# A change to a kernel

A Trainium2 kernel in raw Bass. Each change is traced through the code before it is run; then its result is given, and at the end why.

## The inputs

From the reference program:

~~~python
D_MODEL = 1024
BATCH = 1
SEQ = 256
DEPTH = 2
D_FF = 2816
NORM_EPS = 1e-6
LRU_WIDTH = 512
LRU_HEADS = 8
LRU_HEAD_DIM = LRU_WIDTH // LRU_HEADS
LRU_CONV_WIDTH = 4
LRU_C = 8.0
MLA_HEADS = 8
QK_NOPE_DIM = 64
QK_ROPE_DIM = 32
V_HEAD_DIM = 64
Q_LORA_RANK = 384
KV_LORA_RANK = 256
ROPE_THETA = 10000.0
Q_BLOCK = 128
CONV_CH = 512
CONV_WIDTH = 31
N_BRANCH = 3
IN_A = 2 * LRU_WIDTH
IN_B = Q_LORA_RANK + KV_LORA_RANK + QK_ROPE_DIM
IN_C = 2 * CONV_CH
IN_G = N_BRANCH * D_MODEL
D_IN = IN_A + IN_B + IN_C + IN_G
MAX_POS_OFFSET = 4096
N_HEADS = 16
HEAD_DIM = 64
ATTN_WIDTH = N_HEADS * HEAD_DIM
DILATED_PATTERNS = ((128, 1), (512, 4), (2048, 16))
N_GROUPS = len(DILATED_PATTERNS)
FOX_Q_BLOCK = 128
ROT_DIM = HEAD_DIM // 4
ROPE_THETA_2 = 500000.0
D_FF_2 = -(-8 * D_MODEL // (3 * 256)) * 256
RMS_EPS = 1e-6
NEG_INF = -1e30
N_MIXERS = 2
N_A_LAYERS = (DEPTH + 1) // 2
N_B_LAYERS = DEPTH // 2
_drawn_inputs = setup_inputs
def setup_inputs(seed=0):
    out = dict(first_inputs(seed))
    for name, value in second_inputs(seed + 1).items():
        if name != "x":
            out[name + "_2"] = value
    return out
def setup_inputs(seed=0):
    import zlib
    import numpy as np
    out = dict(_drawn_inputs(seed))
    spreads = {}
    factors = {'ffn1_norm': 3.658,
     'mix_norm': 2.968,
     'lru_b_gate': 8.0,
     'q_norm': 8.0,
     'kv_norm': 8.0,
     'conv_ln_g': 3.847,
     'conv_ln_b': 3.898,
     'ffn2_norm': 4.258,
     'a_norm_2': 6.989,
     'b_norm_2': 6.551,
     'ffn_norm_2': 2.667,
     'final_norm_2': 2.667}
    for name, (base, spread) in spreads.items():
        noise = np.random.default_rng([zlib.crc32(name.encode()), seed]).standard_normal(out[name].shape)
        drawn = base * np.exp(spread * noise) if base else spread * noise
        out[name] = __import__('jax').numpy.asarray(drawn.astype(out[name].dtype))
    for name, factor in factors.items():
        out[name] = (out[name] * factor).astype(out[name].dtype)
    return out
~~~

## The kernel

This version passes the check below. Parts that the changes do not touch are left out, as marked.

~~~python
from contextlib import ExitStack
import numpy as np
import concourse.bass as bass
from concourse import mybir
F32, F32R, BF16, I32 = mybir.dt.float32, mybir.dt.float32r, mybir.dt.bfloat16, mybir.dt.int32
ACT, ALU = mybir.ActivationFunctionType, mybir.AluOpType
AX = mybir.AxisListType.X
P = 128
S, D, DEPTH = 256, 1024, 2
RB = S // P
KT = D // P
FF = 2816
UNITS = FF // 256
W = 512
SLOT = 2048
LRU, CONV, TAPS, LTAPS = 512, 512, 31, 4
QR, KVR, NOPE, ROPE, VD, MH = 384, 256, 64, 32, 64, 8
QK = NOPE + ROPE
HD, NH, GROUPS, ROT = 64, 16, 3, 16
CONV_DVE = 3
EPS = 1e-6
# ... lines 22 to 94 left out
KEYS = ("slot", "turn", "thi", "tdve", "tact", "x", "norm", "gain", "ffn", "unit", "udve", "uact", "mix", "head")
# ... lines 96 to 99 left out
        self.ffn_scale, self.layer = ffn_scale, layer
        self.first, self.final = first, final
        self.next, self.early = None, False
        self.by_residue = self.loads_final_gain = False
        self.slot, self.unit, self.udve, self.uact = at["slot"], at["unit"], at["udve"], at["uact"]
        self.turn, self.thi, self.tdve, self.tact = at["turn"], at["thi"], at["tdve"], at["tact"]
        self.x, self.norm, self.gain, self.ffn, self.mix, self.head = (at[k] for k in ("x", "norm", "gain", "ffn", "mix", "head"))
        self.ring, self.third = at["slot"] % 3, at["slot"] // 3
def bases():
    assert all(COUNTS[p].get("turn", 0) % 2 == 0 for p in COUNTS)
    at, phases = dict.fromkeys(KEYS, 0), []
# ... lines 111 to 115 left out
    for (before, b), (p, after) in zip(phases, phases[1:]):
        after.by_residue = p == "dil"
# ... lines 118 to 127 left out
CON = {}
for _n, _c in (("ident", P), ("invf", ROPE // 2), ("upper", P), ("mask_s", 2 * P), ("mask_d", RB * W), ("dcos", RB * ROT // 2), ("dsin", RB * ROT // 2)):
    CON[_n] = (sum(c for _, c in CON.values()), _c)
FIRST = CON["upper"][0]
NCON = sum(c for _, c in CON.values())
CHUNKS = [("pb0", W), ("pb1", QR + KVR + ROPE - W), ("g00", W), ("g01", W), ("g10", W), ("g11", W), ("g20", W), ("g21", W),
          ("y20", W), ("y21", W)]
def program(nc, w_stream, gains, vecs, gate_w, chunks, b_f, fins, consts, x_in, positions, out):
    ctx = ExitStack()
    with ctx:
        def sb(name, shape, dt=F32):
            return ctx.enter_context(nc.sbuf_tensor(name, shape, dt))
        def sem(name):
            return ctx.enter_context(nc.semaphore(name))
        raw = sb("raw", [P, 3, SLOT])
        whi = sb("whi", [P, 3, SLOT], F32R)
        wlo = sb("wlo", [P, 3, SLOT], F32R)
# ... lines 145 to 149 left out
        con = sb("con", [P, NCON])
        identb = sb("identb", [P, P], BF16)
        maskb = sb("maskb", [P, 2 * P + RB * W], BF16)
        ones = sb("ones", [P, P])
        mean_w = sb("mean_w", [P, P])
        vec = sb("vec", [P, NVEC])
        gain, gain_f = sb("gain", [P, KT]), sb("gain_f", [P, KT])
        small = sb("small", [P, 256])
        arena = sb("arena", [P, 22600])
# ... lines 159 to 163 left out
        ident = con_("ident")
# ... lines 165 to 168 left out
        ss, rs, rs8, ss4, rs4 = sm(2), sm(2), sm(2), sm(4), sm(4)
        mhalf, lsc, lexp, lt = sm(8), sm(4), sm(4), sm(20)
        negmax, den, rden = sm(32), sm(32), sm(32)
        posf, bf_bc = sm(2), sm(NH)
        rs_res, rs_f, ss8, ss_f = sm(2), sm(2), sm(8), sm(4)
        posi = sb("posi", [P, RB], I32)
        mcos, msin = sb("mcos", [P, RB, ROPE // 2]), sb("msin", [P, RB, ROPE // 2])
        ang = sb("ang", [P, 4, RB * ROPE // 2])
# ... lines 177 to 203 left out
        junk = arena[:, o_junk:o_junk + D]
        f_sg, f_h = region(o_mla, RB, 256), region(o_mla + 512, RB, 256)
        gfin = arena[:, o_g:o_g + D]
# ... lines 207 to 213 left out
        d_x = region(16384, RB, D)
# ... lines 215 to 219 left out
        x_o = region(15616, RB, D)
        x_lf = region(17664, 6, RB * NH)
        rscr = [region(o_junk + 256 * n, RB, MH, 16) for n in range(4)]
        loaded = [sem(f"loaded{r}") for r in range(3)]
        hi_done, lo_done, slot_used = sem("hi_done"), sem("lo_done"), sem("slot_used")
        turned, thi, tdve, tact = sem("turned"), sem("turn_hi"), sem("turn_dve"), sem("turn_act")
        x_done, ss_done, r_done = sem("x_done"), sem("ss_done"), sem("r_done")
        silu_done, h_row, ffn_out = sem("silu_done"), sem("h_row_done"), sem("ffn_out_in_psum")
        udve, uact = sem("unit_out_dve"), sem("unit_out_act")
# ... lines 229 to 235 stand in the diff
        pv_done, o_done, item_out = sem("pv_done"), sem("o_row_done"), sem("dil_item_out")
        rs_turned, rs_moved = sem("rs_by_residue_in_psum"), sem("rs_by_residue")
        gain_made, xg_done = sem("combined_gain"), sem("x_times_final_gain")
        lat_row, lat_ss, lat_r = sem("latent_row"), sem("latent_ss"), sem("latent_r")
        lam_dve, lam_act = sem("lambda_dve"), sem("lambda_act")
        pads, xpad_in, xa_done, gates_in, gates_out = sem("pads"), sem("xpad_in"), sem("xa_done"), sem("gates_in_psum"), sem("gates_out")
        tanh_done, sqrt_done, ya_f, ya_hi, ya_lo = (sem(n) for n in ("tanh_done", "sqrt_done", "ya_row", "ya_hi", "ya_lo"))
        sig_out, conv_done, mean_in, cent_done, sq_done, var_in, vare_done, rstd_done, cnorm_done, csilu_done, yc_hi, yc_lo = (
            sem(n) for n in ("glu_sig", "conv_done", "mean_in_psum", "centred", "sq_done", "var_in_psum", "var_eps",
                             "rstd_done", "conv_normed", "conv_silu", "yc_hi", "yc_lo"))
        rope_q, rope_k, conv_pool = sem("rope_q"), sem("rope_k"), sem("conv_pool")
        ix_done, scan_done = sem("i_times_x"), sem("scan_done")
        g_row_in, g_sig = sem("gate_row"), sem("gate_sig")
        merged_done = sem("merged_done")
        rot_done, fox_act, fox_dve, fox_pe, fox_ones = sem("rot_done"), sem("fox_act"), sem("fox_dve"), sem("fox_c_in_psum"), sem("fox_ones")
        stored, pool_waits = sem("stored"), sem("pool_waits")
        phases, _ = bases()
# ... lines 253 to 256 left out
        def run_phases(eng, phase):
            for p, b in phases:
                phase(p, b)
        def ring(b, i):
            return (b.ring + i) % 3
        def third(b, i):
            return b.third + (b.ring + i) // 3
        def product_in(eng, b, units, name):
            eng.wait_ge(slot_used, b.slot + units.slots_upto(name))
        def unit_products(eng, b, j):
            eng.wait_ge(slot_used, b.slot + (2 if isinstance(j, int) and j == 0 else j * 3 + 1))
        def gate_up(b, j):
            if isinstance(j, int) and j == 0:
# ... lines 270 to 276 stand in the diff
            if groups == 1:
                return psum[:, bank0 + h % 2, rb * P:rb * P + n]
            if rb == 0:
                return psum[:, {4: 4, 6: 5}[bank0], 0:n]
            first_bank = {4: 2, 6: 6}[bank0]
# ... lines 282 to 303 left out
        def dil_tiles(u, group):
            pair_, t, g = dil_chunks(u)[group[0]]
            first = "qk".index(t) * GROUPS + g
            return d_T[pair_ % 3][:, first:first + len(group)], [dil_chunks(u)[n][1] for n in group]
        def dil_out(tile):
            return (braT[:, 0, tile], braT[:, 1, tile]) if tile < 4 else (latT[:, 0, tile - 4], latT[:, 1, tile - 4])
        def over(ap, n):
# ... lines 311 to 321 stand in the diff
            sp.dma_start(gain_f[:], gains[sum("gain" in COUNTS[p] for p, _ in phases)]).then_inc(rest_in, 16)
            def load(b, i, more=0):
                sp.wait_ge(lo_done, b.slot + more + (i + 1))
                src = w_stream[bass.ds(b.slot + more + (i + 3), 1)].rearrange("a p n -> (a p) n")
                sp.dma_start(raw[:, ring(b, i)], src).then_inc(loaded[ring(b, i)], 16)
            def next_gain(b):
                sp.wait_ge(tdve, b.tdve + 4)
                src = gains[bass.ds(b.gain + 1, 1)].rearrange("a p n -> (a p) n")
                sp.dma_start(gain[:], src).then_inc(gain_in, 16)
            def ffn(b):
                for i in range(8):
                    load(b, i)
                if not b.final:
                    next_gain(b)
                if b.first:
                    sp.wait_ge(x_done, b.x + 4)
                    sp.dma_start(vec[:], vecs[bass.ds(b.layer, 1)].rearrange("a p n -> (a p) n")).then_inc(vec_in, 16)
                    sp.dma_start(arena[:, o_mla + 5120:o_mla + 6144],
                                 gate_w[bass.ds(b.layer, 1)].rearrange("a p n -> (a p) n")).then_inc(gw_in, 16)
                if b.loads_final_gain:
                    sp.wait_ge(x_done, b.x + 4)
                    sp.dma_start(gfin, fins[1 if b.final else 0].partition_broadcast(P)).then_inc(fin_in, 16)
                with sp.Fori(0, UNITS - 4 if b.final else UNITS - 3) as j:
                    for i in range(8, 11):
                        load(b, i, more=j * 3)
                load(b, 3 * UNITS - 4 if b.final else 3 * UNITS - 1)
            def mix(b):
                chunk_at = (0, 1, 2, 12, 14, 20, 22, 24, 26, 29)
                for i in range(COUNTS["mix"]["slot"]):
                    for c in range(len(CHUNKS)):
                        if chunk_at[c] == i:
                            if c >= 3:
                                sp.wait_ge(bias_used, b.mix * len(CHUNKS) + (c - 2))
                            cols = CHUNKS[c][1]
                            src = chunks[bass.ds(b.mix * len(CHUNKS) + c, 1), 0:cols].rearrange("a n -> (a n)")
                            sp.dma_start(bias[:, c % 3, 0:cols], src.partition_broadcast(P)).then_inc(bias_in[c % 3], 16)
# ... lines 358 to 360 left out
            def heads_mixer(p):
                def run(b):
                    for i in range(COUNTS[p]["slot"]):
                        if i == 8:
                            next_gain(b)
# ... lines 366 to 382 stand in the diff
                    if b.by_residue:
                        act.wait_ge(gain_made, 1)
                for n in (2 * half, 2 * half + 1):
                    act.wait_ge(turned, b.turn + n + 1)
                    for i in range(2):
                        ins = act.activation(in_order(b, xTh[:, 2 * n + i]), by_token(b, tbank(n)[:, i * S:(i + 1) * S]), ACT.Copy,
                                             scale=gain[:, 2 * n + i:2 * n + i + 1])
                    ins.then_inc(thi, 1)
            def squares(b):
                act.wait_ge(x_done, b.x + 4)
                for rb in range(RB):
                    act.activation(junk, x[:, rb], ACT.Square, accum_out=ss[:, rb:rb + 1]).then_inc(ss_done, 1)
# ... lines 395 to 412 left out
            def attention(b, heads, h0, groups, p_rows, p_cols, tail=lambda h: None):
                lag = buffers(groups)
                def turned_out(h):
# ... lines 416 to 418 left out
                    if groups == 1:
                        act.activation(p_cols[h % 2], psum[:, 6 + h % 2, 0:3 * P], ACT.Copy).then_inc(pt_act, 1)
                    else:
                        act.activation(p_cols[h % 2][:, 0:groups * P], turned_p(groups, h, 0), ACT.Copy).then_inc(pt_act, 1)
                for h in range(h0, h0 + heads):
                    for rb in range(RB):
# ... lines 425 to 427 left out
                        signal(act.activation(p_rows[h % 2][rb], scores(groups, h, rb), ACT.Exp, bias=negmax[:, 2 * h + rb:2 * h + rb + 1],
                                              accum_out=den[:, rb * NH + h:rb * NH + h + 1]), exp_done, groups, rb)
                        if rb == (0 if groups > 1 else 1) and h >= h0 + lag:
                            turned_out(h - lag)
                for h in range(h0 + heads - lag, h0 + heads):
                    turned_out(h)
                    tail(h)
            def unit_wait(b, plan, name):
# ... lines 436 to 442 stand in the diff
                split(b, 1)
                def silu(j):
                    unit_products(act, b, j)
                    for rb in range(RB):
                        act.activation(f_sg[:, rb], gate_up(b, j)[:, rb, 0:256], ACT.Silu, scale=rs[:, rb:rb + 1]).then_inc(silu_done, 1)
                def h_hi(j):
                    for rb in range(RB):
                        act.wait_ge(turned, b.turn + j * 2 + (5 + rb))
                        act.activation(h_of(b, j, 0)[:, :, rb * P:(rb + 1) * P], psum[:, 6 + rb, 0:256].rearrange("p (t s) -> p t s", s=P),
                                       ACT.Copy).then_inc(thi, 1)
                def unit(j, ahead=3):
                    split(b, -1, more=j * 3, thirds=j)
                    h_hi(j - 1)
                    split(b, 0, more=j * 3, thirds=j)
                    silu(j)
                    if ahead == 3:
# ... lines 459 to 464 stand in the diff
                if not b.final:
                    split(b, 3 * UNITS - 2)
                h_hi(UNITS - 1)
                if b.next and b.next.by_residue:
                    act.wait_ge(x_done, b.next.x + 2)
                    half_squares(0, 0)
                next_norm(b)
                if not b.final:
                    split(b, 3 * UNITS - 1)
# ... lines 474 to 476 left out
            def mix(b):
# ... lines 478 to 610 left out
            def dil(b):
# ... lines 612 to 640 left out
                def exp(i):
# ... lines 642 to 644 left out
                    act.activation(d_p[i % 2], psum[:, 4 + i % 2], ACT.Exp, bias=negmax[:, i:i + 1],
                                   accum_out=den[:, i:i + 1]).then_inc(exp_done, 1)
# ... lines 647 to 692 left out
            def fox(b):
# ... lines 694 to 709 left out
                def heads_out(t, dst, half):
                    for n in range(4 * half, 4 * half + 4, 2):
                        act.wait_ge(turned, b.turn + plan.place(f"{t}{n}") + 1)
                        act.activation(dst[0:HD + 2, 2 * n:2 * n + 2], tbank(plan.place(f"{t}{n}"))[0:HD + 2].rearrange("p (t s) -> p t s", s=S),
                                       ACT.Copy).then_inc(tact, 1)
                for t, row, dst, scale in (("q", x_q, x_qT, rs8), ("k", x_k, x_kT, rs)):
                    for n in range(2):
# ... lines 717 to 722 left out
                        if t == "q" and n == 0:
# ... lines 724 to 726 left out
                            act.activation(x_k[:, :, :, HD], c, ACT.Copy, scale=-1.0).then_inc(fox_act, 1)
# ... lines 728 to 730 left out
                upto(12)
                first_o = lambda n: hi_turns(b, plan, f"o{n}", xTh[:, 2 * n:2 * n + 2], at_=4 + n)
                attention(b, NH, 0, 1, x_p, x_pt, tail=lambda h: first_o(h - (NH - 2)))
                upto(13)
                for n in range(2, 4):
                    hi_turns(b, plan, f"o{n}", xTh[:, 2 * n:2 * n + 2])
# ... lines 737 to 749 stand in the diff
            def split(b, i, more=0):
# ... lines 751 to 756 stand in the diff
                    for i in range(2):
                        t = 2 * n + i
                        ins = STT(in_order(b, xTl[:, t]), by_token(b, tbank(n)[:, i * S:(i + 1) * S]), gain[:, t:t + 1],
                                  in_order(b, xTh[:, t].bitcast(F32)), ALU.mult, ALU.subtract)
                    ins.then_inc(tdve, 1)
            def lo_turns(b, plan, name, lo, hi, gains_=None, at_=None):
# ... lines 763 to 765 left out
                if gains_ is None:
                    TT(lo, src[:, 0:tiles * S].rearrange("p (t s) -> p t s", s=S), hi.bitcast(F32), ALU.subtract).then_inc(tdve, 1)
# ... lines 768 to 792 left out
            def residual(u0, scale, ready, quarters):
                for c, rb in quarters:
                    ready(c, rb)
                    xs = x[:, rb, c * W:(c + 1) * W]
                    STT(xs, pair(u0 + c)[:, rb], scale, xs, ALU.mult, ALU.add).then_inc(x_done, 1)
            def times_final_gain(c):
                dve.drain()
                for rb in range(RB):
                    cols = slice(c * W, (c + 1) * W)
# ... lines 802 to 805 left out
            def attention(b, heads, h0, groups, p_cols, o_rows, more=lambda h: None):
# ... lines 807 to 814 left out
                def o_out(h):
# ... lines 816 to 820 left out
                    for rb in range(RB):
                        scale = rden[:, rb * NH + h - 7:rb * NH + h + 1].unsqueeze(2).to_broadcast([P, 8, 64])
# ... lines 823 to 825 left out
                for h in range(h0, h0 + heads):
# ... lines 827 to 832 left out
                    more(h)
                    if h - output_lag(groups) >= h0 and (h - output_lag(groups) - h0) % 8 == 7:
                        o_out(h - output_lag(groups))
                for h in range(h0 + heads - lag, h0 + heads):
                    turned_out(h)
                more(h0 + heads)
                o_out(h0 + heads - 1)
            def unit_wait(b, plan, name):
# ... lines 841 to 847 stand in the diff
                def h_rows(j):
                    for rb in range(RB):
                        dve.wait_ge(silu_done, b.ffn * (2 * UNITS) + j * 2 + (rb + 1))
                        ins = STT(f_h[:, rb], gate_up(b, j)[:, rb, 256:512], rs[:, rb:rb + 1], f_sg[:, rb], ALU.mult, ALU.mult)
                    ins.then_inc(h_row, 1)
                def h_lo(j):
                    for rb in range(RB):
                        dve.wait_ge(thi, b.thi + j * 2 + (5 + rb))
                        rows = slice(rb * P, (rb + 1) * P)
                        TT(h_of(b, j, 1)[:, :, rows], psum[:, 6 + rb, 0:256].rearrange("p (t s) -> p t s", s=P),
                           h_of(b, j, 0)[:, :, rows].bitcast(F32), ALU.subtract).then_inc(tdve, 1)
                def unit(j, ahead=3):
                    split(b, -1, more=j * 3)
                    h_lo(j - 1)
                    split(b, 0, more=j * 3)
                    h_rows(j)
                    if ahead == 3:
                        split(b, 1, more=j * 3)
                h_rows(0)
                with dve.Fori(1, UNITS - 1) as j:
                    unit(j)
                unit(UNITS - 1, ahead=2)
                h_lo(UNITS - 1)
                if not b.final:
                    split(b, 3 * UNITS - 2)
                def ready(c, rb):
# ... lines 874 to 880 stand in the diff
                    times_final_gain(0)
                next_norm(b)
                residual(0, b.ffn_scale, ready, ((1, 0), (1, 1)))
                if b.next and b.next.by_residue:
                    times_final_gain(1)
                if not b.final:
                    split(b, 3 * UNITS - 1)
            def mix(b):
                plan, units, M = Order(MIX_TURNS), Order(MIX_UNITS), b.mix
# ... lines 890 to 927 left out
                def merge(n):
# ... lines 929 to 933 left out
                    cols, g, y = slice(c * W, (c + 1) * W), g_row[:, c], pair(units.place(name))
# ... lines 935 to 1071 left out
            def out_proj(b, units, upto):
                last = units.slots_upto("wo1") - 1
                ready = lambda c, rb: product_in(dve, b, units, f"wo{c}")
# ... lines 1075 to 1079 left out
            def dil(b):
# ... lines 1081 to 1171 left out
                def ready(c, rb):
                    dve.wait_ge(slot_used, b.slot + k + 3 + c)
                def normed_residual(c):
                    for rb in range(RB):
                        ready(c, rb)
                        cols = slice(c * W, (c + 1) * W)
# ... lines 1178 to 1183 left out
            def fox(b):
# ... lines 1185 to 1218 left out
                def more(h):
# ... lines 1220 to 1227 left out
                last = units.slots_upto("wo1") - 1
                def ready(c, rb):
                    dve.wait_ge(slot_used, b.slot + last + c)
                upto(last - 1)
                residual(units.place("wo0"), 1.0, ready, ((0, 0), (0, 1)))
                next_norm(b)
# ... lines 1234 to 1251 stand in the diff
            TS, TT = pool.tensor_scalar, pool.tensor_tensor
            def wait(what, count):
                pool.wait_ge(what, count)
                pool.sem_inc(pool_waits, 1)
            def rms(b):
                wait(ss_done, b.norm * 2 + 2)
                TS(rs, ss, 1.0 / D, EPS, ALU.mult, ALU.add)
                pool.drain()
                TT(rs, rs, mhalf[:, 0:2], ALU.pow)
                pool.drain()
                TS(rs8, rs, HD ** -0.5, None, ALU.mult).then_inc(r_done, 1)
            def double_rms(b):
                wait(ss_done, b.norm * 2 + 2)
# ... lines 1265 to 1278 left out
                TT(rs, rs, rs_f, ALU.mult).then_inc(r_done, 1)
            def rotate(x1, x2, cos, sin, t):
                TT(t[0], x1, cos, ALU.mult)
                TT(t[1], x2, sin, ALU.mult)
                TT(t[2], x2, cos, ALU.mult)
                TT(t[3], x1, sin, ALU.mult)
                pool.drain()
                TT(x1, t[0], t[1], ALU.subtract)
# ... lines 1287 to 1292 stand in the diff
                rms(b)
                wait(lat_row, M + 1)
                t = [ang[:, n].rearrange("p (r n) -> p r n", r=RB) for n in range(4)]
                kpe = pb[:, :, QR + KVR:]
                rotate(kpe[:, :, 0:16], kpe[:, :, 16:32], mcos[:], msin[:], t)
                wait(lat_ss, M + 1)
                TS(rs4[:, 0:2], ss4[:, 0:2], 1.0 / QR, EPS, ALU.mult, ALU.add)
                TS(rs4[:, 2:4], ss4[:, 2:4], 1.0 / KVR, EPS, ALU.mult, ALU.add)
# ... lines 1301 to 1303 left out
                TS(rs4[:, 0:2], rs4[:, 0:2], QK ** -0.5, None, ALU.mult).then_inc(lat_r, 1)
                wait(gates_out, M * 2 + 2)
                TT(gi, gi, xa, ALU.mult).then_inc(ix_done, 1)
                wait(turned, b.turn + (plan.place("val1") + 1))
# ... lines 1308 to 1310 left out
                wait(uact, b.uact + units.upto("uq1", "act"))
# ... lines 1312 to 1330 left out
            def dil(b):
# ... lines 1332 to 1343 left out
            def fox(b):
# ... lines 1345 to 1369 left out
            for op, sign in ((ALU.is_gt, 1.0), (ALU.is_lt, -1.0)):
# ... lines 1371 to 1373 left out
                TT(ang[:, 0], ang[:, 0], ang[:, 2], ALU.add)
            pool.drain()
            TS(ang[:, 0], ang[:, 0], 3.1415925, -3.1415925, ALU.min, ALU.max)
            pool.drain()
            TS(ang[:, 1], ang[:, 0], 0.0, None, ALU.max)
            TS(ang[:, 2], ang[:, 0], 0.0, None, ALU.min)
            pool.drain()
# ... lines 1381 to 1398 stand in the diff
                        for k, (s, w) in enumerate(((hi, whi), (hi, wlo), (lo, whi))):
                            ins = pe.matmul(dst(rb), s(kt)[:, rows], w[:, r, at_:at_ + cols],
                                            start=start and n == 0 and k == 0, stop=stop and n == len(kts) - 1 and k == 2)
                return ins
            def norm_turn(b, n):
                pe.wait_ge(x_done, b.x + (2 if n < 2 else 4))
                if n >= 2 or b.early:
# ... lines 1406 to 1414 left out
            def x_ready(b):
                def ready(kt):
# ... lines 1417 to 1424 left out
            def ffn(b):
                if not b.early:
                    norm_turns(b)
                def up(i, half, ready=never, more=0, j=1):
                    ins = use(b, i, [(4 * half + k, k * W) for k in range(4)], W, xh, xl, ready, lambda rb: gate_up(b, j)[:, rb],
                              half == 0, half == 1, more=more)
                    ins.then_inc(slot_used, 1)
                def down_block(i, j, c, rb, more=0, start=False, stop=False):
                    pe.wait_ge(tdve, b.tdve + j * 2 + 6)
                    pe.wait_ge(lo_done, b.slot + more + (i + 1))
                    r, rows = ring(b, i), slice(rb * P, (rb + 1) * P)
                    hh, hl = h_of(b, j, 0), h_of(b, j, 1)
                    for t in range(2):
                        for k, (s, w) in enumerate(((hh, whi), (hh, wlo), (hl, whi))):
# ... lines 1439 to 1450 stand in the diff
                        pe.wait_ge(tdve, b.tdve + j * 2 + (3 + rb))
                        for t in range(2):
                            ins = pe.transpose(psum[:, 6 + rb, t * P:(t + 1) * P], f_h[:, rb, t * P:(t + 1) * P], ident)
                        ins.then_inc(turned, 1)
                def unit(j, first=False):
                    if not first:
                        pe.wait_ge(h_row, b.ffn * UNITS + j)
                    up(-1, 0, more=j * 3)
                    if first:
                        pe.wait_ge(h_row, b.ffn * UNITS + j)
                    turn_h(j - 1)
                    up(0, 1, more=j * 3)
                    down(1, j - 1, more=j * 3, first=first)
                def last_units():
                    j = UNITS - 1
                    pe.wait_ge(h_row, b.ffn * UNITS + j)
                    up(3 * j - 1, 0)
# ... lines 1468 to 1473 stand in the diff
                    turn_h(j)
                    down_block(before, j - 1, 1, 0)
                    down_block(last, j, 0, 0, stop=True).then_inc(ffn_out, 1)
                    down_block(last, j, 0, 1, stop=True).then_inc(ffn_out, 1)
                    down_block(before, j - 1, 1, 1).then_inc(slot_used, 1)
                    norm_turns(b.next)
                    down_block(last, j, 1, 0, stop=True).then_inc(ffn_out, 1)
                    down_block(last, j, 1, 1, stop=True).then_inc(slot_used, 1)
# ... lines 1482 to 1495 stand in the diff
                if t >= 2:
                    before = plan.names[t - 2]
                    if plan.kind[before] == "act":
                        pe.wait_ge(tact, b.tact + plan.upto(before, "act"))
                    else:
                        pe.wait_ge(tdve, b.tdve + plan.upto(before, "split", "dve"))
                for col, rows in parts:
                    ins = pe.transpose(dst[0:rows.shape[1], col:col + P], rows, ident)
# ... lines 1504 to 1510 left out
            def unit_free(b, units, name):
                u = units.place(name)
                if u >= 2:
                    before = units.names[u - 2]
                    if units.kind[before] == "act":
                        pe.wait_ge(uact, b.uact + units.upto(before, "act"))
                    elif units.kind[before] == "dve":
                        pe.wait_ge(udve, b.udve + units.upto(before, "dve"))
# ... lines 1519 to 1527 left out
            def attention(b, heads, h0, groups, p_rows, p_cols, q_of, k_of, masks, v_of, before_pv=lambda: None):
                lag = buffers(groups)
                def qk(h, rb):
# ... lines 1531 to 1534 left out
                    for g0 in range(0, groups, per):
                        gs = range(g0, min(g0 + per, groups))
                        cols = slice(g0 * keys, (gs[-1] + 1) * keys)
# ... lines 1538 to 1593 left out
            def mix(b):
# ... lines 1595 to 1598 left out
                ready = x_ready(b)
# ... lines 1600 to 1699 left out
            def out_proj(b, plan, units, t, i, between):
                def ready(kt):
# ... lines 1702 to 1705 left out
            def dil(b):
# ... lines 1707 to 1840 left out
            def fox(b):
# ... lines 1842 to 1879 left out
                def out(c, k):
                    u = units.place(f"wo{c}")
                    def ready(kt):
# ... lines 1883 to 1903 left out
def weight_slots(a):
# ... lines 1905 to 1908 left out
    def ffn(w1, w2):
        def up(j):
            gu = np.concatenate([w1[:, 256 * j:256 * (j + 1)], w1[:, FF + 256 * j:FF + 256 * (j + 1)]], axis=1)
            yield from unit(gu, 0, W)
        def down(j):
            yield tiles_of(w2, (2 * j, 2 * j + 1), 0, D)
        yield from up(0)
        for j in range(1, UNITS):
            yield from up(j)
            yield from down(j - 1)
        yield from down(UNITS - 1)
    def mix(n):
# ... lines 1921 to 1933 left out
        yield from unit(ukv, 0, D, per=2)
# ... lines 1935 to 1962 left out
def shape_constants():
    i = np.arange(P)
    con = np.zeros((P, NCON), np.float32)
# ... lines 1966 to 1985 left out
def kernel(**inputs):
# ... lines 1987 to 1997 left out
    gains = np.stack([columns(v) for v in norms])
# ... lines 1999 to 2042 left out
~~~

## The check

Each version is built for the chip and then run in the instruction-level simulator with its race detector on. The run must end, and the outputs must be finite and agree with the reference within bounds. A version can fail by a data race, a semaphore race, a deadlock, NaN or inf, wrong values, a read of memory that it has not written, or a refusal by the build. The simulator fills memory that was never written with NaN and refuses most reads of bytes that still belong to an earlier tile.

## Change 1, to the kernel above

~~~diff
--- before.py
+++ after.py
@@ -229,7 +229,10 @@
         gain_in, vec_in, gw_in, fin_in = sem("gain_in"), sem("vec_in"), sem("gate_w_in"), sem("final_gain_in")
         bias_in = [sem(f"bias_in{r}") for r in range(3)]
         bias_used = sem("bias_used")
-        pos_in, con_in, x_loaded, rest_in = sem("positions_in"), sem("first_constants_in"), sem("x_in"), sem("other_constants_in")
+        pos_in, con_in, rest_in = sem("positions_in"), sem("first_constants_in"), sem("other_constants_in")
+        x_loaded = [sem(f"x_in{c}") for c in range(2)]
+        piece_in, piece_hi, piece_lo = [sem(f"first_piece_in{n}") for n in range(4)], sem("first_piece_hi"), sem("first_piece_lo")
+        out_act, out_dve = sem("out_quarter_act"), sem("out_quarter_dve")
         masks_done, trig_act, trig_pool = sem("masks_done"), sem("trig_act"), sem("trig_pool")
         s_in, max_done, exp_done, p_turned = sem("scores_in_psum"), sem("max_done"), sem("exp_done"), sem("p_turned")
         pt_act, pt_dve = sem("pt_out_act"), sem("pt_out_dve")
@@ -270,7 +273,7 @@
                 return pair(1 if b.final else 0)
             return psum[:, 4:6]
         def h_of(b, j, part):
-            t0 = 2 if b.next and isinstance(j, int) and j == UNITS - 1 else 0
+            t0 = 2 if isinstance(j, int) and j == UNITS - 1 else 0
             return braT[:, part, t0:t0 + 2]
         def place(groups, bank0, h, rb):
             n = groups * (rb + 1) * P
@@ -311,11 +314,17 @@
             return ap.unsqueeze(1).to_broadcast([ap.shape[0], n, ap.shape[1]])
         @block.sync
         def _(sp):
-            sp.dma_start(posi[:], positions).then_inc(pos_in, 16)
+            def x_half(c):
+                sp.dma_start(x[:, :, c * W:(c + 1) * W], x_in.rearrange("(r p) c -> p r c", p=P)[:, :, c * W:(c + 1) * W]).then_inc(x_loaded[c], 16)
+            def first_piece(n):
+                sp.dma_start(raw[:, 0, n * W:(n + 1) * W], w_stream[0, :, n * W:(n + 1) * W]).then_inc(piece_in[n], 16)
             sp.dma_start(con[:, 0:FIRST], consts[:, 0:FIRST]).then_inc(con_in, 16)
-            sp.dma_start(x[:], x_in.rearrange("(r p) c -> p r c", p=P)).then_inc(x_loaded, 16)
-            sp.dma_start(gain[:], gains[0]).then_inc(gain_in, 16)
-            for s in range(3):
+            x_half(0)
+            first_piece(0)
+            x_half(1)
+            for n in range(1, 4):
+                first_piece(n)
+            for s in range(1, 3):
                 sp.dma_start(raw[:, s], w_stream[s]).then_inc(loaded[s], 16)
             sp.dma_start(con[:, FIRST:], consts[:, FIRST:]).then_inc(rest_in, 16)
             sp.dma_start(bf_bc, b_f.partition_broadcast(P)).then_inc(rest_in, 16)
@@ -366,17 +375,25 @@
                         load(b, i)
                 return run
             run_phases(sp, lambda p, b: {"ffn": ffn, "mix": mix, "dil": heads_mixer("dil"), "fox": heads_mixer("fox"), "fin": lambda b: None}[p](b))
-            sp.wait_ge(x_done, phases[-1][1].x + 8)
-            sp.dma_start(out.rearrange("(r p) c -> p r c", p=P), x[:]).then_inc(stored, 16)
-            sp.wait_ge(stored, 16)
+            for rb in range(RB):
+                sp.wait_ge(out_dve, rb + 1)
+                sp.dma_start(out[rb * P:(rb + 1) * P, W:], x[:, rb, W:]).then_inc(stored, 16)
+            sp.wait_ge(stored, 16 * 2 * RB)
         @block.scalar
         def _(act):
             def split(b, i, more=0, thirds=0):
                 r = ring(b, i + 2)
-                act.wait_ge(loaded[r], (third(b, i + 2) + thirds) * 16 + 16)
+                act.wait_ge(loaded[r], (third(b, i + 2) + thirds - (ring(b, i + 2) == 0)) * 16 + 16)
                 if not (i == 0 and isinstance(more, int)):
                     act.wait_ge(slot_used, b.slot + more + i)
                 act.activation(whi[:, r], raw[:, r], ACT.Copy).then_inc(hi_done, 1)
+            def first_hi(n):
+                act.wait_ge(piece_in[n], 16)
+                ins = act.activation(whi[:, 0, n * W:(n + 1) * W], raw[:, 0, n * W:(n + 1) * W], ACT.Copy)
+                if n == 3:
+                    ins.then_inc(hi_done, 1)
+                else:
+                    ins.then_inc(piece_hi, 1)
             def norm_hi(b, half):
                 if half == 0:
                     act.wait_ge(gain_in, b.gain * 16 + 16)
@@ -436,7 +453,12 @@
                 product_in(act, b, plan, name)
             def ffn(b):
                 if not b.early:
+                    first_hi(0)
                     norm_hi(b, 0)
+                    for n in range(1, 4):
+                        first_hi(n)
+                    act.wait_ge(loaded[1], 16)
+                    act.activation(whi[:, 1], raw[:, 1], ACT.Copy).then_inc(hi_done, 1)
                 norm_hi(b, 1)
                 squares(b)
                 split(b, 0)
@@ -459,6 +481,10 @@
                         split(b, 1, more=j * 3, thirds=j)
                 act.wait_ge(r_done, b.norm + 1)
                 silu(0)
+                if not b.early:
+                    act.wait_ge(trig_pool, 1)
+                    act.activation(msin[:], ang[:, 0].rearrange("p (r n) -> p r n", r=RB), ACT.Sin)
+                    act.activation(mcos[:], ang[:, 1].rearrange("p (r n) -> p r n", r=RB), ACT.Sin).then_inc(trig_act, 1)
                 with act.Fori(1, UNITS - 1) as j:
                     unit(j)
                 unit(UNITS - 1, ahead=2)
@@ -737,13 +763,29 @@
                 upto(COUNTS["fox"]["slot"] - 2)
                 next_norm(b)
                 upto(COUNTS["fox"]["slot"] - 1)
-            act.wait_ge(trig_pool, 1)
-            act.activation(msin[:], ang[:, 0].rearrange("p (r n) -> p r n", r=RB), ACT.Sin)
-            act.activation(mcos[:], ang[:, 1].rearrange("p (r n) -> p r n", r=RB), ACT.Sin).then_inc(trig_act, 1)
-            for s in range(2):
-                act.wait_ge(loaded[s], 16)
-                act.activation(whi[:, s], raw[:, s], ACT.Copy).then_inc(hi_done, 1)
-            run_phases(act, lambda p, b: {"ffn": ffn, "mix": mix, "dil": dil, "fox": fox, "fin": squares}[p](b))
+            def fin(b):
+                def square(rb, c):
+                    act.wait_ge(x_done, b.x + 2 * rb + c + 1)
+                    n = 2 * rb + c
+                    ins = act.activation(junk[:, 0:W], x[:, rb, c * W:(c + 1) * W], ACT.Square, accum_out=ss8[:, n:n + 1])
+                    if c:
+                        ins.then_inc(ss_done, 1)
+                    act.drain()
+                def out_left(rb):
+                    act.wait_ge(r_done, b.norm + rb + 1)
+                    act.wait_ge(xg_done, 4 + 2 * rb + 2)
+                    act.activation(x[:, rb, 0:W], d_x[:, rb, 0:W], ACT.Copy, scale=rs[:, rb:rb + 1]).then_inc(out_act, 1)
+                    act.wait_ge(out_act, rb + 1)
+                    act.dma_start(out[rb * P:(rb + 1) * P, 0:W], x[:, rb, 0:W]).then_inc(stored, 16)
+                square(0, 0)
+                square(0, 1)
+                square(1, 0)
+                out_left(0)
+                square(1, 1)
+                out_left(1)
+            act.dma_start(posi[:], positions).then_inc(pos_in, 16)
+            act.dma_start(gain[:], gains[0]).then_inc(gain_in, 16)
+            run_phases(act, lambda p, b: {"ffn": ffn, "mix": mix, "dil": dil, "fox": fox, "fin": fin}[p](b))
         @block.vector
         def _(dve):
             TS, TT, STT = dve.tensor_scalar, dve.tensor_tensor, dve.scalar_tensor_tensor
@@ -751,6 +793,14 @@
                 r = ring(b, i + 2)
                 dve.wait_ge(hi_done, b.slot + more + (i + 3))
                 TT(wlo[:, r], raw[:, r], whi[:, r].bitcast(F32), ALU.subtract).then_inc(lo_done, 1)
+            def first_lo(n):
+                if n == 3:
+                    dve.wait_ge(hi_done, 1)
+                else:
+                    dve.wait_ge(piece_hi, n + 1)
+                cols = slice(n * W, (n + 1) * W)
+                ins = TT(wlo[:, 0, cols], raw[:, 0, cols], whi[:, 0, cols].bitcast(F32), ALU.subtract)
+                ins.then_inc(lo_done if n == 3 else piece_lo, 1)
             def norm_lo(b, half):
                 for n in (2 * half, 2 * half + 1):
                     dve.wait_ge(thi, b.thi + (n + 1))
@@ -841,7 +891,14 @@
                 product_in(dve, b, plan, name)
             def ffn(b):
                 if not b.early:
+                    first_lo(0)
                     norm_lo(b, 0)
+                    dve.wait_ge(x_loaded[1], 16)
+                    dve.sem_inc(x_done, 2)
+                    for n in range(1, 4):
+                        first_lo(n)
+                    dve.wait_ge(hi_done, 2)
+                    TT(wlo[:, 1], raw[:, 1], whi[:, 1].bitcast(F32), ALU.subtract).then_inc(lo_done, 1)
                 norm_lo(b, 1)
                 split(b, 0)
                 split(b, 1)
@@ -874,7 +931,20 @@
                     if c == 1 and rb == 1:
                         dve.wait_ge(slot_used, b.slot + 3 * UNITS)
                     else:
-                        dve.wait_ge(ffn_out, b.ffn * 3 + (2 * c + rb + 1))
+                        dve.wait_ge(ffn_out, b.ffn * 3 + (2 * c + rb + 1 if b.next else 2 * rb + c + 1))
+                def last_rows(c, rb):
+                    dve.drain()
+                    cols = slice(c * W, (c + 1) * W)
+                    TT(d_x[:, rb, cols], x[:, rb, cols], gfin[:, cols], ALU.mult).then_inc(xg_done, 1)
+                if not b.next:
+                    dve.wait_ge(fin_in, 32)
+                    residual(0, b.ffn_scale, ready, ((0, 0), (1, 0)))
+                    last_rows(0, 0)
+                    last_rows(1, 0)
+                    for c in range(2):
+                        residual(0, b.ffn_scale, ready, ((c, 1),))
+                        last_rows(c, 1)
+                    return
                 residual(0, b.ffn_scale, ready, ((0, 0), (0, 1)))
                 if b.next and b.next.by_residue:
                     dve.wait_ge(fin_in, 16)
@@ -1234,18 +1304,13 @@
                 residual(units.place("wo0"), 1.0, ready, ((1, 0), (1, 1)))
                 upto(last)
             def fin(b):
-                dve.wait_ge(r_done, b.norm + 1)
-                dve.wait_ge(fin_in, 32)
-                for c in range(2):
-                    for rb in range(RB):
-                        xs = x[:, rb, c * W:(c + 1) * W]
-                        STT(xs, xs, rs[:, rb:rb + 1], gfin[:, c * W:(c + 1) * W], ALU.mult, ALU.mult).then_inc(x_done, 1)
-            dve.wait_ge(x_loaded, 16)
+                for rb in range(RB):
+                    dve.wait_ge(r_done, b.norm + rb + 1)
+                    TS(x[:, rb, W:], d_x[:, rb, W:], rs[:, rb:rb + 1], None, ALU.mult).then_inc(out_dve, 1)
             dve.memset(ones[:], 1.0)
-            dve.memset(mean_w[:], 1.0 / CONV).then_inc(x_done, 4)
-            for s in range(2):
-                dve.wait_ge(hi_done, s + 1)
-                TT(wlo[:, s], raw[:, s], whi[:, s].bitcast(F32), ALU.subtract).then_inc(lo_done, 1)
+            dve.memset(mean_w[:], 1.0 / CONV)
+            dve.wait_ge(x_loaded[0], 16)
+            dve.sem_inc(x_done, 2)
             run_phases(dve, lambda p, b: {"ffn": ffn, "mix": mix, "dil": dil, "fox": fox, "fin": fin}[p](b))
         @block.gpsimd
         def _(pool):
@@ -1287,6 +1352,7 @@
                 return TT(x2, t[2], t[3], ALU.add)
             def mix(b):
                 plan, units, M = Order(MIX_TURNS), Order(MIX_UNITS), b.mix
+                wait(trig_act, 1)
                 wait(x_done, b.x + 4)
                 pool.memset(xpad[:, :, 0:LTAPS - 1], 0.0)
                 pool.memset(cpad[:, :, 0:TAPS - 1], 0.0).then_inc(pads, 1)
@@ -1381,18 +1447,37 @@
             TT(ang[:, 1], ang[:, 1], ang[:, 2], ALU.subtract)
             pool.drain()
             TS(ang[:, 1], ang[:, 1], -1.0, np.pi / 2, ALU.mult, ALU.add).then_inc(trig_pool, 1)
-            wait(trig_act, 1)
-            wait(rest_in, 48)
-            pool.tensor_copy(identb[:], ident)
-            m0 = CON["mask_s"][0]
-            pool.tensor_copy(maskb[:], con[:, m0:m0 + 2 * P + RB * W]).then_inc(masks_done, 1)
-            run_phases(pool, lambda p, b: {"ffn": rms, "mix": mix, "dil": dil, "fox": fox, "fin": rms}[p](b))
+            def masks():
+                wait(rest_in, 48)
+                pool.tensor_copy(identb[:], ident)
+                m0 = CON["mask_s"][0]
+                pool.tensor_copy(maskb[:], con[:, m0:m0 + 2 * P + RB * W]).then_inc(masks_done, 1)
+            def ffn(b):
+                rms(b)
+                if not b.early:
+                    masks()
+            def fin(b):
+                for rb in range(RB):
+                    wait(ss_done, b.norm * 2 + rb + 1)
+                    r = rs[:, rb:rb + 1]
+                    TT(r, ss8[:, 2 * rb:2 * rb + 1], ss8[:, 2 * rb + 1:2 * rb + 2], ALU.add)
+                    pool.drain()
+                    TS(r, r, 1.0 / D, EPS, ALU.mult, ALU.add)
+                    pool.drain()
+                    TT(r, r, mhalf[:, 0:1], ALU.pow).then_inc(r_done, 1)
+            run_phases(pool, lambda p, b: {"ffn": ffn, "mix": mix, "dil": dil, "fox": fox, "fin": fin}[p](b))
         @block.tensor
         def _(pe):
             def use(b, i, kts, cols, hi, lo, ready, dst, start, stop, more=0, order=None, done=None):
                 r = ring(b, i)
-                pe.wait_ge(lo_done, b.slot + more + (i + 1))
+                first = isinstance(i, int) and isinstance(more, int) and b.slot + more + i == 0
+                if not first:
+                    pe.wait_ge(lo_done, b.slot + more + (i + 1))
                 for n, (kt, at_) in enumerate(kts):
+                    if first and n < 3:
+                        pe.wait_ge(piece_lo, n + 1)
+                    elif first:
+                        pe.wait_ge(lo_done, 1)
                     ready(kt)
                     for rb in range(RB):
                         rows = slice(rb * P, (rb + 1) * P)
@@ -1439,12 +1524,10 @@
                             ins = pe.matmul(pair(c)[:, rb], s[:, t, rows], w[:, r, t * D + c * W:t * D + (c + 1) * W],
                                             start=start and t == 0 and k == 0, stop=stop and t == 1 and k == 2)
                     return ins
-                def down(i, j, more=0, first=False, last=False):
+                def down(i, j, more=0, first=False):
                     for c in range(2):
                         for rb in range(RB):
-                            ins = down_block(i, j, c, rb, more, first, last)
-                            if last and not (c == 1 and rb == 1):
-                                ins.then_inc(ffn_out, 1)
+                            ins = down_block(i, j, c, rb, more, first)
                     ins.then_inc(slot_used, 1)
                 def turn_h(j):
                     for rb in range(RB):
@@ -1468,6 +1551,18 @@
                     turn_h(j - 1)
                     up(3 * j, 1)
                     before, last = 3 * j + 1, 3 * j + 2
+                    if not b.next:
+                        down_block(before, j - 1, 0, 0)
+                        down_block(before, j - 1, 1, 0)
+                        pe.wait_ge(h_row, b.ffn * UNITS + UNITS)
+                        turn_h(j)
+                        down_block(before, j - 1, 0, 1)
+                        down_block(last, j, 0, 0, stop=True).then_inc(ffn_out, 1)
+                        down_block(last, j, 1, 0, stop=True).then_inc(ffn_out, 1)
+                        down_block(before, j - 1, 1, 1).then_inc(slot_used, 1)
+                        down_block(last, j, 0, 1, stop=True).then_inc(ffn_out, 1)
+                        down_block(last, j, 1, 1, stop=True).then_inc(slot_used, 1)
+                        return
                     down_block(before, j - 1, 0, 0)
                     down_block(before, j - 1, 0, 1)
                     pe.wait_ge(h_row, b.ffn * UNITS + UNITS)
@@ -1482,14 +1577,9 @@
                 up(0, 0, ready=x_ready(b), j=0)
                 up(1, 1, ready=x_ready(b), j=0)
                 unit(1, first=True)
-                with pe.Fori(2, UNITS - 1 if b.next else UNITS) as j:
+                with pe.Fori(2, UNITS - 1) as j:
                     unit(j)
-                if b.next:
-                    last_units()
-                else:
-                    pe.wait_ge(h_row, b.ffn * UNITS + UNITS)
-                    turn_h(UNITS - 1)
-                    down(3 * UNITS - 1, UNITS - 1, last=True)
+                last_units()
             def turn(b, plan, name, parts, at_=None):
                 t = plan.place(name)
                 dst = tbank(t) if at_ is None else bank(at_)
~~~

### Trace

1. The hunks in order.
 - Semaphores: `x_loaded` becomes two; `piece_in` (four), `piece_hi`, `piece_lo`, `out_act` and `out_dve` are added.
 - `h_of`: the last unit always uses `braT[:, part, 2:4]`.
 - SP start: x arrives in two column halves and slot 0 in four pieces; `posi` and `gain` move to the scalar queue.
 - SP end: stores the right half of each row block.
 - Act: `split` subtracts one from ring 0's count; adds `first_hi`, the trig after `silu(0)`, and a new `fin`.
 - DVE: `first_lo`, two `sem_inc(x_done, 2)`, `last_rows` into `d_x`, and a `fin` that reads `d_x`.
 - Pool: `wait(trig_act, 1)` in mix, `masks` after the first `rms`, and a per-row `fin`.
 - PE: `use` waits per piece on slot 0; `last_units` now serves the final ffn.

2. Does `loaded[0]` still count right? Slot 0 no longer increments it. Slot 3 has ring 0 and third 1, so `split(b, 1)` waits (1 + 0 - 1)*16 + 16 = 16, the first increment. Slot 6 waits 32. In the loop, `split(b, 1, more=j * 3, thirds=j)` with j = 1 covers slot 6: third 1 + 1 - 1 gives 32. Rings 1 and 2 subtract zero. The counts agree.

3. Slot 0 in pieces. Act waits `piece_in[n]` and writes `whi[:, 0, nW:]`. DVE waits `piece_hi` 1, 2, 3, then `hi_done` 1, and increments `piece_lo` three times and `lo_done` once. Slot 1 makes `hi_done` 2 and `lo_done` 2, and `split(b, 0)` waits `hi_done` 3. PE takes kt n at column n*W with `piece_lo` n + 1, or `lo_done` 1 for n = 3. SP's `load(b, 0)` overwrites `raw[:, 0]` after `lo_done` 1, whose producer is the last of four DVE reads. Every piece has its producer before its read.

4. Can the start deadlock? DVE does `sem_inc(x_done, 2)` after `x_loaded[0]`, which PE's turns 0 and 1 need. Act runs `first_hi(0)`, then `norm_hi(b, 0)` on those turns. DVE runs `first_lo(0)` and `norm_lo(b, 0)`, then raises `x_done` to 4 after `x_loaded[1]`. PE's turns 2 and 3 wait 4. Act's later pieces need only DMAs. `gain` is loaded by Act itself before the phases. No wait points backwards, provided only the first phase has `early` false; the lines that set it are left out.

5. Do the memsets lose an order? `mean_w` no longer carries the `x_done` increment, and `sem_inc` belongs to the sequencer. The readers in the mixers follow many later DVE increments, on a queue the Trainium skill's PSUM page calls strict FIFO. This closes for a reader that waits on such an increment; the reading lines are left out.

6. Trig. Pool increments `trig_pool` before it reaches `rms`, and Act's `silu(0)` already waits `r_done`, so Act can proceed. `ang` is rewritten by the mix's `rotate`, now behind `wait(trig_act, 1)`. `masks` waits `rest_in` 48, which is three DMAs of 16. No cycle.

7. The final ffn on PE, UNITS = 11, j = 10. The symbolic loop covers 2 to 9. `last_units` uses slots 29, 30, 31 and 32. `down_block(31, 9, ...)` waits `tdve` 9*2 + 6 = 24, given by `h_lo(9)`. Slot 32 is split in `unit(10, ahead=2)`. `h_hi(10)` writes `braT` 2:4 while PE may still read 0:2 for unit 9, so the changed `h_of` keeps them apart. `slot_used` gains four, reaching 33 = 3*UNITS.

8. `ffn_out` order. PE posts (0,0), (1,0), (0,1) as (c, rb), then `slot_used` for (1,1). `ready` waits 2*rb + c + 1 = 1, 2, 3. The quarters lie in separate banks, so DVE reads one while PE writes another.

9. Act's `fin`. `x_done` comes in the order row 0 left, row 0 right, row 1 left, row 1 right, and `square` waits b.x + 2*rb + c + 1, which matches. `xg_done` stood at 4 after the two `times_final_gain` calls, if each increments twice (those lines are left out); `out_left(0)` waits 6 and `out_left(1)` waits 8. Act overwrites `x[:, rb, 0:W]` only after its own square and DVE's `last_rows` read. The store follows `out_act`. `stored` totals 64 over four DMAs.

10. Pool's `fin` adds two `ss8` columns, drains, scales, drains, and raises to the power. `ss_done` rb + 1 follows the second square, and a drain separates it from the first. The write of `rs[:, 0:1]` follows the last DVE read through `x_done`. Operands are [P, 1] in SBUF and legal.

11. Is DVE's `fin` ordered after `last_rows`? It reads `d_x[:, rb, W:]`, written by DVE's own `TT(d_x[:, rb, cols], ...)`. For rb = 0 the writer is `last_rows(1, 0)`; later calls of `last_rows` begin with `dve.drain()`, which closes row 0.

12. For rb = 1 the writer is `last_rows(1, 1)`. Its drain stands before the TT, and `return` follows. The next DVE work is `wait_ge(r_done, b.norm + 1)`, the TS of row 0, `wait_ge(r_done, b.norm + 2)`, and the TS that reads `d_x[:, 1, W:]`. There is no drain in between.
 - Does the second `r_done` imply the TT finished? It comes from Pool after `ss_done` 2, from `square(1, 1)`, which waits `x_done` b.x + 4. That increment belongs to the residual's STT, issued before the TT.
 - Act's previous step, `out_left(0)`, waits `xg_done` 6, not 8. The wait for 8 is in `out_left(1)`, after `square(1, 1)`.
 So no semaphore chain runs from this TT to its reader.

13. Does same-engine order cover it? The Vector engine page says the pipeline flush between operations does not make a same-engine read-after-write safe. It also says one intervening DVE op removed the stale read on the chip, and the TS of row 0 is such an op. Values would therefore be right; a detector that asks for a semaphore or a drain would still object. Printed read-after-write pairs such as those in `rms` and `rotate` put `drain()` between. The step stays open toward a race.

14. Weighing: counts, banks and waits agree elsewhere, and no deadlock or unwritten read was found. An access without an ordering edge is the DVE read of `d_x[:, 1, W:]` after `last_rows(1, 1)`. If the detector demands an edge, it is flagged on every schedule, as a data race near the end of the run; if engine order suffices, the version passes. The forecast leans narrowly to the race.

Verdict before the run: it fails with a data race (chance of passing: 47 in 100).

### Result

The version failed with a data race.

~~~text
RaceCondition: Single-core race (core 0)
READ(arena) without proper synchronization with prior op WRITE(arena) which is DVE instruction #1356, but this READ is only synchronized with DVE instructions through #1355.
Prior Instruction I-4804 : DVE TensorTensor out=[dt.float32@arena_set+17920:[[22600, 128], [1, 512]]] in=[dt.float32@x_set+1536:[[2048, 128], [1, 512]], dt.float32@arena_set+2560:[[22600, 128], [1, 512]]] op=AluOpType.mult  update:S[x_times_final_gain]++1
Current Instruction I-4808 : DVE TensorScalarPtr wait:S[r_done]>=12 out=[dt.float32@x_set+1536:[[2048, 128], [1, 512]]] in=[dt.float32@arena_set+17920:[[22600, 128], [1, 512]], dt.float32@small_set+3:[[256, 128], [1, 1]]] op0=AluOpType.mult reverse0=False op1=AluOpType.bypass reverse1=False apply_transpose=False is_tensor_scalar_addr=False is_scalar_tensor_tensor=False is_tensor_tensor_scan=False negate_second_output=False  update:S[out_quarter_dve]++1
~~~

## Trying a fix

Step 12 found it: writer I-4804 is the TT of `last_rows(1, 1)`, reader I-4808 is the row 1 TS in DVE's `fin`, and #1355 lies just before that TT (#1356). A drain between them is missing; placed after the last call, it needs no semaphore count.

~~~diff
--- before.py
+++ after.py
@@ -945,4 +945,5 @@
                         residual(0, b.ffn_scale, ready, ((c, 1),))
                         last_rows(c, 1)
+                    dve.drain()
                     return
                 residual(0, b.ffn_scale, ready, ((0, 0), (0, 1)))
~~~

The new drain follows the TT that writes `d_x[:, 1, W:]` and precedes both reads in `fin`, as the later drains already do for row 0. It waits on DVE alone, so no cycle or count changes. The remaining risk is a fault hidden behind the last read, in `out_left(1)`, the stores or the output values, but their printed counts agree, so passing is likely. Chance of passing: 88 in 100.

The patched version passed the check.

The pass confirms that one `dve.drain()` after the last product cures the pair in the check, and that the check finds no further fault; it was not run on a chip. The drain supplies a real order. It orders that product before both TS instructions of `fin`, though the row 0 TS does not need it, and keeps the change whole. A drain between the two TS instructions in `fin` was another place.

## Why change 1 failed

In the check a read of what a compute instruction wrote needs an ordering edge from the write itself or from a later compute instruction or drain of its engine, even when both are on one engine: the detector's message asks for it, and the pass shows that a drain after the write is enough. A wait whose chain starts at an earlier instruction does not supply it. The old `fin` read `x`, whose last writer was covered through `x_done`, `ss_done` and `r_done`.

On a chip, the row 0 TS stands between the two; the Vector engine page of the Trainium skill measured that one intervening DVE op removes the stale read. Only the checker is likely to object (not run).

The trace in hindsight. The forecast was right, and by the real cause. Step 12 decided it: it followed `r_done` back to the STT ahead of the product and found the wait for `xg_done` 8 off the chain. The result settles step 13's open doubt: engine order with one intervening op does not satisfy the detector. The trace named no second fault, and the pass of the patched version shows none in the check. Step 4 (which phase has `early` false), step 5 (readers of `mean_w`), step 8 (the banks of `pair`) and step 9 (the four earlier `xg_done` counts) rested on left-out lines.

To carry over. When a pass is changed to read a new intermediate written by the same engine, follow the wait's chain back to its source increment, and check that it comes from the intermediate's writer or a later compute instruction or drain of that engine, not from an earlier one. Where it does not, and no drain stands between them, put a drain between the write and the read, or let the reader wait on a semaphore that the write increments.
